# A change to a kernel

A Trainium2 kernel in Tile. Each change is traced through the code before it is run; then its result is given, and at the end why.

## The inputs

From the reference program:

~~~python
D_MODEL = 2048
BATCH = 1
SEQ = 256
DEPTH = 1
MIX_WIDTH = D_MODEL
HEAD_DIM = 128
ATTN_WIDTH = MIX_WIDTH // 2
ATTN_HEADS = ATTN_WIDTH // HEAD_DIM
POOL_WIDTH = MIX_WIDTH - ATTN_WIDTH
POOL_WINDOWS = (2, 4, 8, 16)
POOL_GROUPS = len(POOL_WINDOWS)
POOL_GROUP_WIDTH = POOL_WIDTH // POOL_GROUPS
IN_WIDTH = 3 * ATTN_WIDTH + POOL_WIDTH
MOBA_BLOCK = 256
MOBA_TOPK = 3
Q_CHUNK = 64
REL_BUCKETS = 32
REL_MAX_DIST = 1024
D_FF = 256 * ((8 * D_MODEL // 3 + 255) // 256)
CONV_WIDTH = 3
EPS = 1e-6
NEG = -1e30
kernel_name = 'hybrid_moba_pool_convffn'
_drawn_inputs = setup_inputs
def setup_inputs(seed: int = 0) -> dict:
    key = jax.random.key(seed)
    ks = jax.random.split(key, 16)
    f32 = jnp.float32
    nrm = lambda k, shape, s: jax.random.normal(k, shape, f32) * s
    return {
        'x': nrm(ks[0], (BATCH, SEQ, D_MODEL), 1.0),
        'attn_norm_g': 1.0 + nrm(ks[1], (DEPTH, D_MODEL), 0.02),
        'w_in': nrm(ks[2], (DEPTH, D_MODEL, IN_WIDTH), D_MODEL ** -0.5),
        'q_norm_g': 1.0 + nrm(ks[3], (DEPTH, HEAD_DIM), 0.02),
        'k_norm_g': 1.0 + nrm(ks[4], (DEPTH, HEAD_DIM), 0.02),
        'rel_bias': nrm(ks[5], (ATTN_HEADS, REL_BUCKETS), 0.5),
        'pool_w': nrm(ks[6], (DEPTH, POOL_GROUPS, POOL_GROUP_WIDTH, POOL_GROUP_WIDTH), POOL_GROUP_WIDTH ** -0.5),
        'pool_scale': 1.0 + nrm(ks[7], (DEPTH, POOL_WIDTH), 0.1),
        'w_out': nrm(ks[8], (DEPTH, MIX_WIDTH, D_MODEL), MIX_WIDTH ** -0.5),
        'ffn_norm_g': 1.0 + nrm(ks[9], (DEPTH, D_MODEL), 0.02),
        'w_up': nrm(ks[10], (DEPTH, D_MODEL, 2 * D_FF), D_MODEL ** -0.5),
        'conv_w': nrm(ks[11], (DEPTH, CONV_WIDTH, 2 * D_FF), CONV_WIDTH ** -0.5),
        'conv_b': nrm(ks[12], (DEPTH, 2 * D_FF), 0.01),
        'w_down': nrm(ks[13], (DEPTH, D_FF, D_MODEL), D_FF ** -0.5),
    }
def setup_inputs(seed=0):
    import zlib
    import numpy as np
    out = dict(_drawn_inputs(seed))
    spreads = {}
    factors = {'attn_norm_g': 4.403, 'q_norm_g': 8.0, 'k_norm_g': 8.0, 'ffn_norm_g': 4.177, 'conv_b': 8.0}
    for name, (base, spread) in spreads.items():
        noise = np.random.default_rng([zlib.crc32(name.encode()), seed]).standard_normal(out[name].shape)
        drawn = base * np.exp(spread * noise) if base else spread * noise
        out[name] = __import__('jax').numpy.asarray(drawn.astype(out[name].dtype))
    for name, factor in factors.items():
        out[name] = (out[name] * factor).astype(out[name].dtype)
    return out
~~~

## The kernel

This version passes the check below. Parts that the changes do not touch are left out, as marked.

~~~python
from contextlib import ExitStack
import numpy as np
import concourse.bass as bass
import concourse.tile as tile
from concourse import mybir
from concourse._compat import with_exitstack
F32 = mybir.dt.float32
F32R = mybir.dt.float32r
AF = mybir.ActivationFunctionType
OP = mybir.AluOpType
AX = mybir.AxisListType
P = 128
D = 2048
S = 256
NT = S // P
HD = 128
NH = 8
KT = D // P
DFF = 5632
NF = DFF // P
# ... lines 21 to 31 left out
C_FFN, C_PS, C_QG, C_KG, C_CW, C_CB = 0, 16, 24, 25, 26, 26 + 3 * 2 * NF
NPAR = C_CB + 2 * NF
OK = (0, 2, 4, 6, 12, 14, 8, 10)
V_TILES = [((k, 0), (k, 1)) for k in range(KT - 2)] + [((KT - 2, b), (KT - 1, b)) for b in range(2)]
THIRDS = ((0, 8), (8, 16), (16, 22))
MIXED = {8: ((0, 2, 3, 4, 5, 6), (0, 2, 3, 5, 6)), 6: ((0, 2, 3, 4), (0, 1, 2, 3))}
SETS = {8: ({2: 2, 4: 3, 5: 1, 6: 2}, {0: 3, 2: 2, 3: 1, 5: 0, 6: 1}), 6: ({2: 3, 4: 2}, {0: 1, 1: 3, 2: 0, 3: 1})}
STORED = ((0, 10, 0, 0, 0, 8), (0, 18, 0, 0, 2, 4), (0, 26, 0, 0, 4, 7), (0, 34, 0, 0, 6, 6), (0, 42, 0, 1, 0, 6), (0, 50, 0, 1, 2, 6), (1, 10, 1, 0, 0, 8), (1, 18, 1, 0, 2, 4), (1, 26, 1, 0, 4, 7), (1, 34, 1, 0, 6, 6), (1, 42, 1, 1, 0, 6), (1, 50, 1, 1, 2, 6), (2, 10, 2, 0, 0, 8), (2, 18, 2, 0, 2, 4), (2, 26, 2, 0, 4, 7), (2, 34, 2, 1, 1, 8))
HELD = (0, 4, 10)
KEPT = 12
HALVED = 2
TAIL = (10, 6)
# ... lines 44 to 51 stand in the diff
SUMS = 20
def cells(nq):
    free, out = {"c": [0, 2 * KEPT], "sx": [0, SUMS], "cl": [0, 2 * (KT - KEPT)]}, []
    for g in range(nq):
        js = SUMMED[nq]
        wants = [("hid", 3 if g < len(js) and all(js[g] in m for m in MIXED[nq]) else 4)]
# ... lines 58 to 63 left out
    assert all(tag != "cl" or nq == 8 and g >= 6 for g, parts in enumerate(out) for _, tag, _, _ in parts), out
# ... lines 65 to 73 left out
class Joined:
    def __init__(self, starts, *tiles):
        self.starts, self.tiles = starts, list(tiles)
# ... lines 77 to 85 left out
        self.tiles = tiles
# ... lines 87 to 89 left out
def layer(ctx: ExitStack, tc: tile.TileContext, xT, xtok, wts, par, rel_d, ident_d, icnt_d, out):
    nc = tc.nc
    ctx.enter_context(tc.manual_schedule())
    keep = ctx.enter_context(tc.tile_pool(name="keep", bufs=1))
    wpool = ctx.enter_context(tc.tile_pool(name="wpool", bufs=1))
    mm = ctx.enter_context(tc.tile_pool(name="mm", bufs=2, space=bass.MemoryType.PSUM))
# ... lines 96 to 98 left out
    early = ectx.enter_context(tc.tile_pool(name="early", bufs=1))
    def acc(name):
        return mm.tile([P, 2, 512], F32, name=name, tag="acc")
    def aux(name):
        return mm.tile([P, 2, 512], F32, name=name, tag="aux", bufs=1)
    def small(name):
        return sm.tile([P, 512], F32, name=name, tag="small")
    def smalls(name):
        return Banks(small(name), small(name))
    pv = keep.tile([P, NPAR], F32, name="pv")
    def col(c):
        return pv[:, c:c + 1]
    raws, wparts, shift, late = {}, {}, {}, {}
    seven, stored = {}, {}
    def raw_tile():
        return wpool.tile([P, CH], F32, name="raw", tag="raw", bufs=RAWS)
# ... lines 115 to 130 left out
    def whole(c, name):
        n, ring = rings[name]
        return ring[:, c % n * (CH + ROW) + shift.get(2 * c, 0):][:, :CH]
    held = {}
# ... lines 135 to 138 left out
        held[place] = u
        return whole(u // 2, name)[:, half * HALF:(half + 1) * HALF]
    def raw(u):
        return raws[u // 2][:, (u % 2) * HALF:(u % 2 + 1) * HALF]
    def split_piece(u, lo, n, w=None):
# ... lines 144 to 146 left out
        w = raw(u)[:, lo:lo + n] if w is None else w
        nc.scalar.activation(wh, w, AF.Copy)
        nc.vector.tensor_tensor(wl, w, wh.bitcast(F32), op=OP.subtract)
    by_halves = {2}
    def raw_of(u):
        return raw(u - 1 if u - 1 in seven else u + 1 if u in seven else u)
    def split_high(u):
        wparts[u] = wpart(u, "wh"),
        nc.scalar.activation(wparts[u][0], raw_of(u), AF.Copy)
# ... lines 156 to 183 left out
        w = late["early"] = keep.tile([P, CH], F32, name="w", tag="cl")
# ... lines 185 to 246 left out
    def k_tiles(name):
        return Joined(HELD, keep.tile([P, HELD[1], 2, S], F32R, name=name, tag="h"), k_part(name, 1), k_part(name, 2))
    def c_head(name):
        return keep.tile([P, KEPT, 2, S], F32R, name=name, tag="c")
    def c_tail(name):
        return keep.tile([P, KT - KEPT, 2, S], F32R, name=name, tag="cl")
    def c_tiles(name, tail):
        return Joined((0, KEPT), c_head(name), c_tail(tail))
    def k_part(name, i):
        return keep.tile([P, 6, 2, S], F32R, name=name, tag=f"h{i}")
    xh = k_tiles("xh")
    xboth = keep.tile([P, KEPT * 2 * S], F32, name="xboth", tag="c")
    xsq = keep.tile([P, 2, 4 * S], F32, name="xsq", tag="cl"), early.tile([P, 2, 4 * S], F32, name="xsq", tag="s0")
    ident = keep.tile([P, P], F32, name="ident")
    ones = keep.tile([P, P], F32, name="ones")
    G0 = (KT - 1) * S
    W0 = G0 + KT + S
    def xin(k):
        o = (k - 1) * S if k else G0 + KT
# ... lines 266 to 271 left out
    PAIRS = range(6, KT, 2)
    def x_high(k):
        nc.scalar.activation(xh[:, k, 0, :], xin(k), AF.Copy, scale=gain(k))
    def x_low(k):
        nc.vector.scalar_tensor_tensor(xh[:, k, 1, :], xin(k), gain(k),
                                       xh[:, k, 0, :].bitcast(F32), op0=OP.mult, op1=OP.subtract)
# ... lines 278 to 282 left out
    ps = small("ps_start")
# ... lines 284 to 296 left out
    nc.vector.tensor_scalar(xh[:, 0, 0, :], xin(0), gain(0), None, op0=OP.mult)
# ... lines 298 to 312 left out
    rel = early.tile([NH, 32], F32, name="rel")
    rsb = early.tile([NH, L], F32, name="rsb", tag="e", bufs=2)
    icnt = early.tile([P, 4, S], F32, name="icnt")
# ... lines 316 to 322 left out
    def bias_rows():
# ... lines 324 to 328 left out
        for b, ms in runs.items():
            nc.gpsimd.tensor_copy(rsb[:, ms[0]:ms[-1] + 1], rel[:, 31 - b:32 - b].to_broadcast([NH, len(ms)]))
        nc.gpsimd.dma_start(band, rsb[:, None, :].to_broadcast([NH, BAND, L]))
    def bias_tile(h0):
        t = early.tile([P, 4, S], F32, name="T", tag="T")
        for p0 in range(0, P, BAND):
            src = bass.AP(tensor=band.tensor, offset=band.offset + h0 * BAND * L + P - 1 - p0,
                          ap=[[L - 1, BAND], [BAND * L, 4], [1, S]])
            nc.gpsimd.dma_start(t[p0:p0 + BAND], src)
        return t
    def rsqrt(dst, t, n, pool, tag):
# ... lines 340 to 342 left out
        nc.scalar.activation(r, s, AF.Exp, scale=-0.5)
        nc.vector.tensor_tensor(s, r, r, op=OP.mult)
        nc.vector.scalar_tensor_tensor(s, s, -0.5, t, op0=OP.mult, op1=OP.mult)
        nc.vector.scalar_tensor_tensor(dst, s, 1.5, r, op0=OP.add, op1=OP.mult)
    def mean_sq(dst, ps):
        nc.vector.tensor_scalar(dst, ps, 1.0 / D, EPS, op0=OP.mult, op1=OP.add)
    st = {}
    few = keep.tile([P, ROW - 16], F32, name="few")
    qs = few[:, :1]
    e1 = keep.tile([P, NT], F32, name="e1")
    r1 = keep.tile([P, NT], F32, name="r1")
    rrow = keep.tile([P, S], F32, name="rrow", tag="rrow")
    xsum = early.tile([P, S], F32, name="xsum")
# ... lines 356 to 364 left out
    def stats1():
        ps = small("ps_row")
        nc.tensor.matmul(ps[:, :S], ones, xsum, start=True, stop=True)
        t = early.tile([P, S], F32, name="trow")
        mean_sq(t, ps[:, :S])
        t1 = early.tile([P, NT], F32, name="t1")
        d = early.tile([P, P], F32, name="diag")
        for h in range(NT):
            nc.vector.tensor_tensor_reduce(d, t[:, h * P:(h + 1) * P], ident, 1.0, 0.0, op0=OP.mult, op1=OP.add,
                                           accum_out=t1[:, h:h + 1])
        nc.vector.tensor_scalar(e1, t1, EPS, None, op0=OP.mult)
        rsqrt(r1, t1, NT, early, "n")
        nc.vector.tensor_scalar(qs, col(C_QG), HD ** -0.5, None, op0=OP.mult)
        st["trow"] = t
# ... lines 379 to 385 stand in the diff
        m = early.tile([P, NT * 4], F32, name="m", tag="m")
        nc.vector.tensor_reduce(m, sq, axis=AX.X, op=OP.add)
        for t in range(NT):
            nc.vector.tensor_scalar(m[:, t * 4:t * 4 + 4], m[:, t * 4:t * 4 + 4], 1.0 / HD,
# ... lines 390 to 400 stand in the diff
                nc.tensor.transpose(ps[:, o // 512, o % 512:o % 512 + P], n[:, t * 4 + h, :], ident)
        dst = early.tile([P, 4, S], F32, name=name, tag=name)
        nc.scalar.activation(dst, ps.rearrange("p a (h t) -> p (a h) t", t=S), AF.Copy, scale=gc)
        return dst
    hst = {}
    HALVES = ((0, slice(0, P)), (1, slice(P, L)))
    def scores(h, qT, kT, T):
        j = h % 4
        ps = small("ps_s")
        for t, s in HALVES:
            nc.tensor.matmul(ps[:, s], qT[:, j, t * P:(t + 1) * P], kT[:, j, :(t + 1) * P],
                             start=(t == 0), stop=True, skip_group_check=True)
        e = early.tile([P, L], F32, name="e", tag="e", bufs=2)
        mx = early.tile([P, 4], F32, name="mx", tag="mx", bufs=2)
        for t, s in HALVES:
            nc.vector.tensor_tensor_reduce(e[:, s], ps[:, s], T[:, j, (1 - t) * P:], 1.0, NEG, op0=OP.add, op1=OP.max,
                                           accum_out=mx[:, t:t + 1])
        nc.vector.tensor_scalar(mx[:, :2], mx[:, :2], -1.0, None, op0=OP.mult)
        for t, s in HALVES:
            nc.scalar.activation(e[:, s], e[:, s], AF.Exp, bias=mx[:, t:t + 1], accum_out=mx[:, 2 + t:3 + t])
        hst[h] = e, mx
    def normalise(h):
        e, mx = hst[h]
        nc.vector.reciprocal(mx[:, 2:4], mx[:, 2:4])
        for t, s in HALVES:
            nc.vector.tensor_scalar(e[:, s], e[:, s], mx[:, 2 + t:3 + t], None, op0=OP.mult)
    def probs_T(h):
        e = hst[h][0]
        ps = small("ps_eT")
        for b in range(3):
            nc.tensor.transpose(ps[:, b * P:(b + 1) * P], e[:, b * P:(b + 1) * P], ident)
        eT = early.tile([P, L], F32, name="eT", tag="eT", bufs=2)
        for t, s in ((0, slice(0, S)), (1, slice(S, L))):
            nc.scalar.activation(eT[:, s], ps[:, s], AF.Copy, scale=r1[:, t:t + 1])
        hst[h] = eT
    def head_out(h):
        eT = hst.pop(h)
        ps = aux("ps_av")[:, 0, :]
        hs = slice(h * HD, (h + 1) * HD)
        nc.tensor.matmul(ps[:, :S], v[:, 0, hs], eT[:, :S], start=True, stop=False, skip_group_check=True)
        nc.tensor.matmul(ps[:, P:S], v[:, 1, hs], eT[:, S:L], start=False, stop=True, skip_group_check=True)
        if "cat" not in st:
            st["cat"] = c_tiles("cat", "cat")
        cat = st["cat"]
        nc.scalar.activation(cat[:, h, 0, :], ps[:, :S], AF.Copy)
        nc.vector.tensor_tensor(cat[:, h, 1, :], ps[:, :S], cat[:, h, 0, :].bitcast(F32), op=OP.subtract)
    PAD = 16
    pa = [early.tile([P, 2, PAD + S], F32, name=f"pa{i}") for i in range(3)]
# ... lines 449 to 452 left out
    def halves_high(dst, ps):
        for m in each(ps):
            nc.scalar.activation(dst[:, m, :], ps[:, m, S:], AF.Copy)
# ... lines 456 to 461 left out
    def pool_window(ps, g):
        s = early.tile([P, 2, S], F32, name="pst", tag=("sq", "hn")[g % 2])
        eng = nc.gpsimd if g else nc.vector
        add_halves(s, ps)
        eng.tensor_tensor(pa[0][:, :, PAD:], s, rrow[:, None, :].to_broadcast([P, 2, S]), op=OP.mult)
# ... lines 467 to 471 left out
        eng.tensor_tensor(s, cur[:, :, PAD:], icnt[:, g:g + 1, :].to_broadcast([P, 2, S]), op=OP.mult)
        eng.tensor_tensor(s, s, pa[0][:, :, PAD:], op=OP.subtract)
        st["win", g] = s
    def pool_mixed(g):
        s = st.pop(("win", g))
        c = slice(8 + 2 * g, 10 + 2 * g)
        nc.scalar.activation(st["cat"][:, c, 0, :], s, AF.Copy)
        nc.vector.tensor_tensor(st["cat"][:, c, 1, :], s, st["cat"][:, c, 0, :].bitcast(F32), op=OP.subtract)
    def pool_half(u, g0):
        wh, wl = wparts.pop(u)
        cat = st["cat"]
        for i in range(2):
            g = g0 - i
            if g == 1:
                ps = [small("ps_pool")[:, :S] for m in range(2)]
            else:
                t = (aux if g == 2 else acc)("ps_pool")
# ... lines 489 to 493 left out
            st["pool", i] = ps
        for i in range(2):
            g, ps = g0 - i, st.pop(("pool", i))
            parts = [(8 + 2 * g + m, ps[m], col(C_PS + 2 * g + m)) for m in range(2)]
            for k, src, gc in parts:
                nc.scalar.activation(cat[:, k, 0, :], src, AF.Copy, scale=gc)
            for k, src, gc in parts:
                nc.vector.scalar_tensor_tensor(cat[:, k, 1, :], src, gc, cat[:, k, 0, :].bitcast(F32),
                                               op0=OP.mult, op1=OP.subtract)
    pending, now = {}, [0]
    XK, XT = range(0, KT, 4), range(0, KT, 2)
    steps, hooks = [], []
    def tok_block(act, ks, post, alloc=acc):
        box, runs = {}, []
        for i, k0 in enumerate(ks):
            def run(u, i=i, k0=k0):
                if i == 0:
                    box["ps"] = alloc("ps_tok")
                last = i == len(ks) - 1
                tok_half(u, act(), k0, box["ps"], i == 0, last)
                if last:
                    post(box["ps"])
            runs.append([run])
        return runs
    def v_blocks():
        box, runs = {}, []
# ... lines 520 to 526 stand in the diff
                    if k == KT - 1:
                        v_evac(box["ps"][b], b)
            runs.append([run])
        return runs
    def feat_block(act, post, alloc=acc):
        box, runs = {}, []
        for i, k0 in enumerate(XK):
            def run(u, i=i, k0=k0):
                if i == 0:
                    box["ps"] = alloc("ps_feat")
                feat_half(u, act(), k0, box["ps"], i == 0, i == 3)
                if i == 3:
                    post(box["ps"])
# ... lines 540 to 542 left out
    def after(u, f):
        hooks.append((u, f))
    def seven_tiles(pool, i):
        s = pool.tile([P, 3072], F32R, name=f"s{i}", tag={2: "h2", 3: "h1"}.get(i, f"s{i}"))
# ... lines 547 to 549 left out
        late["s"][0] = seven_tiles(late["pool"], 0)
    def open_temps(down):
        if "ctx" in late:
            late["ctx"].close()
        late["ctx"] = ExitStack()
        late["temps"] = late["ctx"].enter_context(tc.tile_pool(name="temps", bufs=1))
# ... lines 556 to 565 stand in the diff
        late["pool"] = pool
        late["x2"] = pool.tile([P, NT, D], F32, name="x2")
        nc.sync.dma_start(late["x2"], xtok)
        sx = late["sums_of"] = pool.tile([P, SUMS, 2, P], F32R, name="sx")
        late["sx"] = [sx[:, 4 * i:4 * i + 4] for i in range(len(OUT_MIXED))]
        late["s"] = [seven_tiles(pool, 0), None, None, None]
        open_temps(False)
        late["ss"] = few[:, 8:16].rearrange("p (t b) -> p t b", t=NT)
    def add_to_x2(ps, b, t, c=slice(0, 512)):
# ... lines 575 to 577 left out
    def residual(ps, b):
        for t in range(NT):
# ... lines 580 to 585 left out
    def x2_T(b):
# ... lines 587 to 589 left out
        ps = (smalls if b else aux)("ps_x2T")
        for f in range(4):
            for t in range(NT):
# ... lines 593 to 596 left out
        for f in range(4):
            k = 4 * b + f
            nc.scalar.activation(dst[:, k, 0, :], x2T[f], AF.Copy, scale=col(C_FFN + k))
        for f in range(4):
            k = 4 * b + f
            nc.vector.scalar_tensor_tensor(dst[:, k, 1, :], x2T[f], col(C_FFN + k),
                                           dst[:, k, 0, :].bitcast(F32), op0=OP.mult, op1=OP.subtract)
    def stats2():
        ms, r = few[:, 16:16 + NT], few[:, 20:20 + NT]
        nc.vector.tensor_reduce(ms, late["ss"], axis=AX.X, op=OP.add)
        mean_sq(ms, ms)
        rsqrt(r, ms, NT, None, "n2")
        late["dg"] = late["temps"].tile([P, NT, P], F32, name="dg", tag="fs", bufs=2)
        for t in range(NT):
            nc.vector.tensor_scalar(late["dg"][:, t, :], ident, r[:, t:t + 1], None, op0=OP.mult)
    def more_sets():
        for i in (2, 3):
            late["s"][i] = seven_tiles(keep, i)
# ... lines 615 to 621 left out
    def row2():
        late["rrow"] = keep.tile([P, S], F32, name="rrow2", tag="rrow")
        ps = small("ps_row")
# ... lines 625 to 631 left out
    def conv(ps, f0_, which, then):
        pool = late["temps"]
        u = pool.tile([P, 2, S], F32, name="fs", tag="fs", bufs=2)
        cw = [[col(C_CW + i * 2 * NF + f0_ + m) for i in range(3)] for m in range(2)]
        made = []
        halves_high(u, ps)
        def scaled():
            halves_low(u, ps)
            nc.vector.tensor_tensor(u, u, late["rrow"][:, None, :].to_broadcast([P, 2, S]), op=OP.mult)
        def taps():
# ... lines 642 to 650 left out
            for m in range(2):
                nc.scalar.activation(y[:, m, :], u[:, m, :], AF.Identity, scale=cw[m][2], bias=col(C_CB + f0_ + m))
                nc.scalar.activation(a[:, m, :], u[:, m, :], AF.Copy, scale=cw[m][1])
            for m in range(2):
                nc.scalar.activation(u[:, m, :], u[:, m, :], AF.Copy, scale=cw[m][0])
            made.extend((y, a))
        def added():
            y = made[0]
            for d, a in enumerate((made[1], u), 1):
# ... lines 660 to 669 left out
    def value(ps, g, j):
        if j == 0:
            late["hid"], late["sx"] = [], []
            late["cells"] = {"c": keep.tile([P, 2 * KEPT, 2, P], F32R, name="hid", tag="c"), "sx": late["sums_of"]}
        mixed = j in late["mixed"]
        for kind, tag, c, n in CELLS[late["nq"]][j]:
            if tag not in late["cells"]:
                late["cells"][tag] = keep.tile([P, 2 * (KT - KEPT), 2, P], F32R, name="hid", tag=tag)
            late[kind].append(late["cells"][tag][:, c:c + n])
        hid = late["hid"][j]
        n = hid.shape[1]
        def then(y):
            nc.vector.tensor_tensor(y, y, late["gate"], op=OP.mult)
            if mixed:
                token_sums(y)
            cells = y.rearrange("p k (t n) -> p (k t) n", n=P)[:, :n]
            later(1, lambda: nc.scalar.activation(hid[:, :, 0, :], cells, AF.Copy))
            later(2, lambda: nc.vector.tensor_tensor(hid[:, :, 1, :], cells, hid[:, :, 0, :].bitcast(F32),
                                                     op=OP.subtract))
            if mixed:
                later(2, lambda: sums_split(j, part=0))
                later(3, lambda: sums_split(j, part=1))
        conv(ps, NF + 2 * g, 1, then)
    def token_sums(y, s=None):
        eng = nc.gpsimd if "mixed" in late else nc.vector
# ... lines 695 to 697 left out
        for n, (a, b, op) in enumerate(((a21, a22, OP.add), (s[:, 0, :], a11, OP.subtract), (a11, a21, OP.subtract),
                                        (a12, s[:, 1, :], OP.subtract))):
            eng.tensor_tensor(s[:, n, :], a, b, op=op)
    def sums_split(i, s=None, part=None):
        sx, s = late["sx"], late["sums"] if s is None else s
        if part != 1:
            nc.scalar.activation(sx[i][:, :, 0, :], s, AF.Copy)
        if part != 0:
            nc.vector.tensor_tensor(sx[i][:, :, 1, :], s, sx[i][:, :, 0, :].bitcast(F32), op=OP.subtract)
# ... lines 707 to 713 stand in the diff
    def mixed_sums(k):
        cat = st["cat"].bitcast(F32)
        y = late["temps"].tile([P, 2, S], F32, name="fs", tag="fs", bufs=2)
        nc.vector.tensor_tensor(y, cat[:, k:k + 2, 0, :], cat[:, k:k + 2, 1, :], op=OP.add)
        token_sums(y)
    def triple(ps, act, w, first, last, skip=False):
        for n, (a, i) in enumerate(((0, 0), (1, 0), (0, 1))):
            nc.tensor.matmul(ps, act[a], w[i], start=(first and n == 0), stop=(last and n == 2), skip_group_check=skip)
    def down_pair(bp, nq, final, kind="down"):
        box, runs = {}, []
        mixed, sets, summed = MIXED[nq][bp], SETS[nq][bp], SUMMED[nq]
        order = ORDER[nq]
        mixer, heads = kind == "mixer", kind == "heads"
# ... lines 727 to 733 stand in the diff
        def hid(j, h, t):
            k = order[j]
            if kind == "down":
                return [late["hid"][k][:, 2 * (1 - h) + t, a, :] for a in range(2)]
            act = xh if heads else st["cat"]
            return [act[:, k + 1 - h, a, t * P:(t + 1) * P] for a in range(2)]
        def sums(i, n):
            return [late["sx"][i][:, n, a, :] for a in range(2)]
        def bank(t, b):
            return box["tok"][t][:, b, :]
# ... lines 744 to 754 stand in the diff
                t13, (s1, s4) = wparts.pop(u + 1), late["s"][seven[u]]
                triple(box["p5"], sums(i, 0), part(t13, 0), first, last)
                triple(box["p7"], sums(i, 2), part(t13, 1), first, last)
                triple(box["aux"][:, 0, :], hid(j, 0, 0), s1, first, last)
                triple(box["aux"][:, 1, :], sums(i, 1), part(s4, 0), first, last)
            else:
                b2, s4 = wparts.pop(u - 1), late["s"][seven[u - 1]][1]
                triple(bank(0, 1), sums(i, 3), part(b2, 0), j == 0, False, end)
                triple(bank(0, 0), hid(j, 1, 0), part(b2, 1), j == 0, False, end)
                triple(bank(1, 0), hid(j, 1, 1), part(s4, 1), j == 0, False, end)
        def quad(u, j, h):
            w = wparts.pop(u)
            closes = j == nq - 1 and h == 1
# ... lines 768 to 780 stand in the diff
            nc.vector.tensor_tensor(x2, src, x2, op=OP.add)
            return lambda: nc.sync.dma_start(out[:, t, cols_], x2)
        def last_quad(us, j):
            ws = [wparts.pop(u) for u in us]
            full = slice(0, 512)
            add_out(1, 1, full, bank(1, 1))
            ends = [small("ps_end")[:, :256] for _ in range(2)]
            pieces = [(t, b, full, bank(t, b), False) for t, b in ((0, 0), (0, 1), (1, 0))]
            pieces += [(1, 1, slice(256 * i, 256 * i + 256), ends[i], True) for i in range(2)]
            for t, b, c, ps, first in pieces:
                for h, w in enumerate(ws):
                    w = [p[:, c] for p in part(w, b if h == 0 else 1 - b)]
                    for n, (a, i) in enumerate(((0, 0), (1, 0), (0, 1))):
                        nc.tensor.matmul(ps, hid(j, h, t)[a], w[i], start=(first and h == 0 and n == 0),
                                         stop=(h == 1 and n == 2), skip_group_check=True)
                if t or b:
                    stores = [add_out(t, i, c, bank(t, i)) for i in range(2)] if t == 0 else [add_out(t, b, c, ps)]
# ... lines 798 to 801 left out
        def add_part(n):
            x2 = late["x2"][:, :, 1024 * bp:1024 * (bp + 1)]
            pa_, p7 = box["aux"], box["p7"]
            if apart and n < 4:
                if n == 0:
                    box["st"] = keep.tile([P, 2, 1024], F32, name="st", tag="h")
                    s = box["st"][:, 0, :]
                    nc.scalar.activation(s[:, :512], pa_[:, 0, :], AF.Copy)
                    nc.vector.tensor_tensor(s[:, 512:], pa_[:, 1, :], s[:, :512], op=OP.add)
                    add_by_dma(x2[:, 0, :], s)
                elif n == 1:
                    s = box["st"][:, 1, :512]
                    nc.vector.tensor_tensor(s, p7, box["st"][:, 0, 512:], op=OP.add)
                    for b in range(2):
                        add_by_dma(x2[:, 1, 512 * b:512 * (b + 1)], s)
            elif n in (0, 2):
                if n and behind:
                    s = box["st"][:, 512:1024]
                else:
                    s = late["pool"].tile([P, 4, P], F32, name="s", tag="s").rearrange("p a n -> p (a n)")
                    nc.scalar.activation(s, p7 if n else pa_[:, 0, :], AF.Copy)
# ... lines 823 to 825 left out
            elif n == 3:
                x = x2[:, 1, :].rearrange("p (b n) -> p b n", n=512)
                nc.vector.tensor_tensor(x, pa_[:, 1:2, :].to_broadcast([P, 2, 512]), x, op=OP.add)
            else:
                x, p5 = x2[:, :, 512:], box["st"][:, :512] if behind else box["p5"]
                nc.vector.tensor_tensor(x, p5[:, None, :].to_broadcast([P, 2, 512]), x, op=OP.add)
        def new_st():
            box["st"] = late["pool"].tile([P, 3072], F32, name="st", tag="s0")
        def save_parts():
            new_st()
            for i, p in enumerate((box["p5"], box["p7"])):
                nc.scalar.activation(box["st"][:, 512 * i:512 * i + 512], p, AF.Copy)
# ... lines 838 to 844 stand in the diff
            elif n == 1:
                k, q = box["raw"]
# ... lines 847 to 856 stand in the diff
                return
            x2 = late["x2"][:, :, 1024 * bp:1024 * (bp + 1)]
            for t in range(NT):
                if mixer:
                    nc.vector.tensor_tensor(x2[:, t, :], box["tok"][t].rearrange("p b n -> p (b n)"), x2[:, t, :],
                                            op=OP.add)
                    continue
                if apart:
                    if t == 0:
                        box["st"] = keep.tile([P, 2, 1024], F32, name="st", tag="cl")
                    st_ = box["st"][:, t, :]
                else:
                    if t == 0 and not behind:
                        new_st()
                    st_ = box["st"][:, 1024 * (t + 1):1024 * (t + 2)]
                nc.scalar.activation(st_, box["tok"][t].rearrange("p b n -> p (b n)"), AF.Copy)
                add_by_dma(x2[:, t, :], st_)
            if apart:
                for t in range(NT):
                    nc.gpsimd.dma_start(out[:, t, 1024 * bp:1024 * (bp + 1)], x2[:, t, :])
            elif not mixer and not behind:
                new_set()
        end = final and bp == 1
        apart = final and bp == 0
        behind = kind == "down" and bp == 1 and not final
        for j in range(nq):
            for h in range(2):
                at = 2 * j + h
                def run(u, j=j, h=h, at=at):
                    if j in mixed:
                        quad_sums(u, j, h)
                    elif end and j == nq - 1:
# ... lines 889 to 892 left out
                run.seven = sets.get(j, 0) if j in mixed and h == 0 else None
                acts = [run]
                if behind and at == s_end + 1:
                    acts.append(save_parts)
                for i, n in enumerate(() if behind else range(2) if heads else (4, 0, 1) if apart else (4, 0, 1, 2, 3) if mixer else range(5)):
                    if at == s_end + 1 + (i * (rest - 1) // 5 if end else 0):
                        acts.append(lambda n=n: (head_parts if heads else add_part)(n))
                        run.adds = not end
                if at == 2 * nq - 1 and not end:
                    acts.append(lambda: close(0))
                    run.closes = True
                    run.adds = True
                runs.append(acts)
        if behind:
            for n, u in enumerate((3, 4, 6, 6, 7)):
                after(len(steps) + 2 * nq + u, lambda n=n: add_part(n))
            after(len(steps) + 2 * nq + 8, new_set)
        return runs
# ... lines 911 to 924 stand in the diff
        after(len(steps) + (2 if g else 0), lambda g=g: pool_mixed(g))
    assert AHEAD not in PAIRS
    for a, u in enumerate((2, 4, 7, 10)):
        after(u, lambda a=a: square(a))
    after(5, lambda: add_squares(0, squares(1, 0, 4 * S), 4 * S))
    after(8, lambda: add_squares(0, squares(2, 0, 4 * S), 4 * S))
    after(11, lambda: (add_squares(0, squares(3, 0, 4 * S), 4 * S), add_squares(0, squares(0, 2 * S, 4 * S), 2 * S),
                       nc.vector.tensor_tensor(xsum, squares(0, 0, S), squares(0, S, 2 * S), op=OP.add), head_sums()))
    after(10, load_consts)
    after(18, stats1)
    after(44, lambda: rsqrt(rrow, st["trow"], S, early, "w"))
# ... lines 936 to 956 stand in the diff
        if b == 0:
            steps.insert(o0 + 2, [lambda u: pool_half(u, 3)])
            steps.insert(o0 + 5, [lambda u: pool_half(u, 1)])
    after(o0 + 3, open_late)
    after(o0 + 11, lambda: x2_T(0))
    for i, j in enumerate(OUT_MIXED):
        after(o0 + 6 + 2 * i, lambda j=j: mixed_sums(OUT_ORDER[j]))
        after(o0 + 7 + 2 * i, lambda i=i: sums_split(i))
    after(len(steps) - 1, lambda: open_temps(True))
    steps += down_pair(1, 8, False, "mixer")
    f0 = len(steps)
# ... lines 968 to 970 left out
    after(f0 - 1, lambda: [square_sum(b, t) for t in range(NT) for b in (2, 3)])
# ... lines 972 to 977 left out
    for n, (g0, g1) in enumerate(THIRDS):
        nq = g1 - g0
        third.append((len(steps), nq))
        after(len(steps), lambda nq=g1 - g0: late.update(mixed=range(len(SUMMED[nq])), nq=nq))
        for g in range(g0, g1):
            one = feat_block(lambda: late["h"], lambda ps, g=g: gate(ps, g),
                             acc if g > g0 else smalls if n else aux)
            two = feat_block(lambda: late["h"], lambda ps, g=g, j=g - g0: value(ps, g, j))
            steps += one + two if g else [step for both in zip(one, two) for step in both]
        steps[-1][0].adds = True
        after(len(steps) + 4, lambda: open_temps(True))
        after(len(steps), more_sets)
        for bp in range(2):
            steps += down_pair(bp, nq, n == len(THIRDS) - 1)
        if n < len(THIRDS) - 1:
            for i in range(2):
                after(len(steps) - TAIL[i], lambda i=i: tail_load(i + 1))
        after(len(steps) - 1, lambda n=n: open_temps(False) if n < len(THIRDS) - 1 else late["ctx"].close())
    for n, at, m, b, j, ahead in STORED:
        at += third[n][0]
        u0, nq = third[m]
        u = u0 + 8 * nq + b * 2 * nq + 2 * j
        after(at - 1, lambda: both(late["s"][0][0], late["early"][:, :512], low=False))
        after(at, early_sums)
        after(at + 2, lambda: last_sums(late["early"], late["t13"]))
        after(at + 3, lambda: both(late["s"][0][1], late["early"][:, 1024:], low=False))
        after(at + 4, lambda: only_low(late["s"][0][1], late["early"][:, 1024:]))
        after(at + 1, lambda c=u // 2: early_store(c, 0))
        after(at + 5, lambda c=u // 2: early_store(c, 1))
        after(u - ahead, lambda c=u // 2, i=SETS[nq][b].get(j, 0): load_set(c, i))
    for n, at, m, b, j, ahead in STORED:
        u0, nq = third[m]
        after(third[n][0] + at - 4, lambda c=(u0 + 8 * nq + b * 2 * nq + 2 * j) // 2: early_load(c))
    for u, f in hooks:
        steps[u].append(f)
    n = len(steps)
    assert n == 2 * wts.shape[0], (n, wts.shape)
    shift.update((u, getattr(steps[u][0], "shift", 0)) for u in range(n))
    seven.update((u, i) for u, i in ((u, getattr(steps[u][0], "seven", None)) for u in range(n)) if i is not None)
    def has(u, what):
        return u < n and getattr(steps[u][0], what, False)
    def step(u):
        now[0] = u
        run, *acts = steps[u]
# ... lines 1022 to 1024 left out
    for u in range(n):
# ... lines 1026 to 1029 left out
        sums = u in seven or u - 1 in seven or (ahead - 1 in seven and has(u, "closes")) or has(u, "adds")
# ... lines 1031 to 1050 left out
def chunks(w_in, pool_w, w_out, w_up, w_down):
    def tok(w, c0, ks):
        return [w[k * P:(k + 2) * P, c0:c0 + 512].reshape(2, P, 512).transpose(1, 0, 2).reshape(P, HALF) for k in ks]
    def feat(w, c0, ks=range(0, KT, 4)):
        return [w[k * P:(k + 4) * P, c0:c0 + 256].reshape(4, P, 256).transpose(1, 0, 2).reshape(P, HALF) for k in ks]
    def halves(w, c0, ks):
        both = []
        for k in ks:
            top, low = (w[i * P:(i + 1) * P, c0:c0 + 1024] for i in (k + 1, k))
            both += [top, np.concatenate([low[:, 512:], low[:, :512]], axis=1)]
        return both
# ... lines 1062 to 1070 stand in the diff
    pw = feat(pool_w[::-1].reshape(4 * 256, 256), 0, (0, 4))
    out += [*o[:2], pw[0], *o[2:4], pw[1], *o[4:]]
    out += tok(w_out, 512, OK)
    out += halves(w_out, 1024, OUT_ORDER)
    for g0, g1 in THIRDS:
        for g in range(g0, g1):
            one, two = feat(w_up, 256 * g), feat(w_up, DFF + 256 * g)
            out += one + two if g else [w for both in zip(one, two) for w in both]
        for c0 in range(0, D, 1024):
            out += halves(w_down, c0, [2 * (g0 + g) for g in ORDER[g1 - g0]])
    return np.stack([np.concatenate(out[i:i + 2], axis=1) for i in range(0, len(out), 2)])
def kernel(x, attn_norm_g, w_in, q_norm_g, k_norm_g, rel_bias, pool_w, pool_scale,
# ... lines 1083 to 1085 left out
    x, w_in, pool_w, w_out, w_up, w_down = (np.asarray(a)[0] for a in (x, w_in, pool_w, w_out, w_up, w_down))
    def cols(a):
        a = np.asarray(a)[0]
        return a.reshape(-1, P).T
    par = np.concatenate([cols(ffn_norm_g), cols(pool_scale), cols(q_norm_g),
                          cols(k_norm_g), cols(conv_w), cols(conv_b)], axis=1)
    icnt = np.zeros((P, 4, S), np.float32)
    for g, w in enumerate(WINDOWS):
        icnt[:, g, :] = np.float32(1.0) / np.minimum(np.arange(S) + 1, w).astype(np.float32)
    tokens = x.T.reshape(KT, P, S)
    arrays = {
        "xT": np.concatenate([*tokens[1:], cols(attn_norm_g), tokens[0], w_in[:P, 2048:2560]], axis=1),
        "xtok": x.reshape(NT, P, D).transpose(1, 0, 2),
        "wts": chunks(w_in, pool_w, w_out, w_up, w_down),
        "par": par,
        "rel": np.asarray(rel_bias)[:, ::-1],
        "ident": np.eye(P, dtype=np.float32),
        "icnt": icnt,
    }
    arrays = {f"in_{k}": np.ascontiguousarray(a) for k, a in arrays.items()}
# ... lines 1106 to 1108 left out
    out = nc.dram_tensor("out", (P, NT, D), F32, kind="ExternalOutput").ap()
# ... lines 1110 to 1112 left out
    return np.ascontiguousarray(r.results[0]["out"].transpose(1, 0, 2)).reshape(1, S, D)
~~~

## The check

Each version is built for the chip and then run in the instruction-level simulator with its race detector on. The run must end, and the outputs must be finite and agree with the reference within bounds. A version can fail by a data race, a semaphore race, a deadlock, NaN or inf, wrong values, a read of memory that it has not written, or a refusal by the build. The simulator fills memory that was never written with NaN and refuses most reads of bytes that still belong to an earlier tile. Tile gives a tile its slot at its first write; tiles of one tag take their slots in the order in which the code first writes them, while other ready work may be reordered; a deadlock over slots is found when the kernel is built.

## Change 1, to the kernel above

~~~diff
--- before.py
+++ after.py
@@ -44,8 +44,9 @@
 SUMMED = {n: sorted(set(a + b)) for n, (a, b) in MIXED.items()}
 OUT_MIXED = (1, 2, 4, 5)
 OUT_SETS = {2: 1, 5: 1}
-HEADS_MIXED = (3, 5, 6)
-HEADS_SETS = {3: 1, 6: 1}
+HEADS_MIXED = (3, 5, 6), (2, 3, 5)
+HEADS_SETS = {3: 1, 6: 1}, {2: 1, 3: 0, 5: 1}
+HEADS_ORDER = range(0, KT, 2), (0, 2, 6, 10, 4, 12, 8, 14)
 OUT_ORDER = (12, 14, 0, 2, 8, 4, 6, 10)
 ORDER = {n: [js.index(j) if j in js else len(js) + j - sum(i < j for i in js) for j in range(n)]
          for n, js in SUMMED.items()}
@@ -379,7 +380,7 @@
     v = early.tile([P, NT, NH * HD], F32, name="v")
     def v_evac(ps, b):
         nc.scalar.activation(v[:, :, b * 512:(b + 1) * 512], ps, AF.Copy)
-    def head_norm(ps, name, pool=early, tag="hn"):
+    def head_norm(ps):
         sq = early.tile([P, NT * 4, HD], F32, name="sq", tag="sq")
         psv = ps.rearrange("p t (h d) -> p (t h) d", d=HD)
         nc.scalar.activation(sq, psv, AF.Square)
@@ -390,11 +391,9 @@
                                     e1[:, t:t + 1], op0=OP.mult, op1=OP.add)
         r = early.tile([P, NT * 4], F32, name="hr", tag="hr")
         rsqrt(r, m, NT * 4, early, "h")
-        n = pool.tile([P, NT * 4, HD], F32, name=name, tag=tag)
-        nc.vector.tensor_tensor(n, psv, r[:, :, None].to_broadcast([P, NT * 4, HD]), op=OP.mult)
-        return n
-    def head_T(n, gc, name):
-        ps = acc("ps_T")
+        nc.vector.tensor_tensor(psv, psv, r[:, :, None].to_broadcast([P, NT * 4, HD]), op=OP.mult)
+        return psv
+    def head_T(n, gc, name, ps):
         for h in range(4):
             for t in range(NT):
                 o = h * S + t * P
@@ -520,7 +519,7 @@
         for i, tiles in enumerate(V_TILES):
             def run(u, i=i, tiles=tiles):
                 if i == 0:
-                    box["ps"] = [acc("ps_v") for b in range(2)]
+                    box["ps"] = [acc("ps_v") for b in range(2)][::-1]
                 w = wparts.pop(u)
                 for j, (k, b) in enumerate(tiles):
                     tok_tile([p[:, j * 512:(j + 1) * 512] for p in w], xh, k, box["ps"][b], k == 0, k == KT - 1)
@@ -556,10 +555,10 @@
         if down:
             late["s"][1] = seven_tiles(late["temps"], 1)
     def open_heads():
-        hs = keep.tile([P, 3 + len(HEADS_MIXED), 1024], F32R, name="hs", tag="c")
+        hs = keep.tile([P, 3 + len(HEADS_MIXED[0]), 1024], F32R, name="hs", tag="c")
         late["s"] = [seven_tiles(early, 0), [[hs[:, 0, :512], hs[:, 0, 512:]], [hs[:, 1, :], hs[:, 2, :]]]]
         late["sx"] = [hs[:, 3 + i, :].rearrange("p (n a t) -> p n a t", n=4, a=2)
-                      for i in range(len(HEADS_MIXED))]
+                      for i in range(len(HEADS_MIXED[0]))]
     def open_late():
         ectx.close()
         pool = ctx.enter_context(tc.tile_pool(name="late", bufs=1))
@@ -707,7 +706,7 @@
     def head_sums():
         hn, sq = early.tile([P, 2, 4, P], F32, name="s", tag="hn"), early.tile([P, 4, P], F32, name="s", tag="sq")
         late["heads"] = hn[:, 0], hn[:, 1], sq
-        for j, s in zip(HEADS_MIXED, late["heads"]):
+        for j, s in zip(HEADS_MIXED[0], late["heads"]):
             for k in (2 * j, 2 * j + 1):
                 nc.scalar.activation(xin(k), xin(k), AF.Copy, scale=gain(k))
             token_sums(xboth[:, (2 * j - 1) * S:(2 * j + 1) * S].rearrange("p (k n) -> p k n", n=S), s)
@@ -727,7 +726,8 @@
         if mixer:
             mixed, sets, summed, order = OUT_MIXED, OUT_SETS, OUT_MIXED, OUT_ORDER
         if heads:
-            mixed, sets, summed, order = HEADS_MIXED, HEADS_SETS, HEADS_MIXED, XT
+            mixed, sets, order = HEADS_MIXED[bp], HEADS_SETS[bp], HEADS_ORDER[bp]
+            summed = mixed
         normal = next(j for j in range(nq) if j not in mixed) if mixed[0] == 0 else None
         s_end = 2 * mixed[-1] + 1
         rest = 2 * nq - 1 - s_end
@@ -744,11 +744,15 @@
         def part(w, c):
             return [p[:, 512 * c:512 * (c + 1)] for p in w]
         def banks():
+            if heads and bp == 0:
+                box["aux"] = acc("ps_p")
             box["tok"] = [(aux if heads and t == 0 else acc)("ps_down") for t in range(NT)]
         def quad_sums(u, j, h):
             first, last, i = j == mixed[0], j == mixed[-1], summed.index(j)
             if first and h == 0:
-                box["aux"], box["p5"], box["p7"] = (acc if heads else aux)("ps_p"), small("ps_p5"), small("ps_p7")
+                if "aux" not in box:
+                    box["aux"] = (acc if heads else aux)("ps_p")
+                box["p5"], box["p7"] = small("ps_p5"), small("ps_p7")
             if j == 0 and h == 0:
                 banks()
             if h == 0:
@@ -768,13 +772,17 @@
             fresh = h == 0 and j == 0
             if fresh:
                 banks()
-            for n, (a, i) in enumerate(((0, 0), (1, 0), (0, 1))):
-                for t in range(NT):
-                    for b in range(2):
-                        nc.tensor.matmul(bank(t, b), hid(j, h, t)[a], part(w, b if h == 0 else 1 - b)[i],
-                                         start=(n == 0 and h == 0 and (fresh or j == normal and t == b == 1)),
-                                         stop=(closes and n == 2),
-                                         skip_group_check=end)
+            passes = list(enumerate(((0, 0), (1, 0), (0, 1))))
+            if heads and (fresh or closes):
+                turns = [(p, t) for t in ((1, 0) if bp else (0, 1)) for p in passes]
+            else:
+                turns = [(p, t) for p in passes for t in range(NT)]
+            for (n, (a, i)), t in turns:
+                for b in range(2):
+                    nc.tensor.matmul(bank(t, b), hid(j, h, t)[a], part(w, b if h == 0 else 1 - b)[i],
+                                     start=(n == 0 and h == 0 and (fresh or j == normal and t == b == 1)),
+                                     stop=(closes and n == 2),
+                                     skip_group_check=end)
         def add_out(t, b, c, src):
             cols_ = slice((2 * bp + b) * 512 + c.start, (2 * bp + b) * 512 + c.stop)
             x2 = late["x2"][:, t, cols_]
@@ -838,7 +846,11 @@
         def head_parts(n):
             pa_, p5, p7 = box["aux"], box["p5"], box["p7"]
             if n == 0:
-                box["raw"] = k, q = [early.tile([P, NT, 512], F32, name=t + "raw", tag=t + "T") for t in "kq"]
+                if bp:
+                    r = early.tile([P, 2, NT, 512], F32, name="kqraw", tag="s0")
+                    box["raw"] = k, q = r[:, 0], r[:, 1]
+                else:
+                    box["raw"] = k, q = [early.tile([P, NT, 512], F32, name=t + "raw", tag=t + "T") for t in "kq"]
                 nc.scalar.activation(k[:, 0, :], pa_[:, 0, :], AF.Copy)
                 nc.vector.tensor_tensor(q[:, 0, :], pa_[:, 1, :], k[:, 0, :], op=OP.add)
                 nc.vector.tensor_tensor(k[:, 1, :], p7, q[:, 0, :], op=OP.add)
@@ -847,10 +859,11 @@
                 nc.vector.tensor_tensor(q[:, 1, :], p5, k[:, 1, :], op=OP.add)
                 nc.vector.tensor_tensor(q[:, 0, :], p5, q[:, 0, :], op=OP.add)
         def heads_end():
-            for b, raw_ in enumerate(box["raw"]):
-                for t in range(NT):
+            for t in (1, 0) if bp else (0, 1):
+                for b, raw_ in enumerate(box["raw"]):
                     nc.vector.tensor_tensor(raw_[:, t, :], bank(t, b), raw_[:, t, :], op=OP.add)
-            st["k", 0], st["qraw"] = head_norm(box["raw"][0], "kn"), box["raw"][1]
+            st["k", bp], st["q", bp] = head_norm(box["raw"][0]), box["raw"][1]
+            st["ps", bp] = box["aux"]
         def close(u):
             if heads:
                 heads_end()
@@ -911,14 +924,11 @@
     steps += v_blocks()
     h0 = len(steps)
     after(12, open_heads)
-    st["k", 0, "end"] = st["q", 0, "end"] = h0 + 15
-    for i in range(len(HEADS_MIXED)):
+    for i in range(len(HEADS_MIXED[0])):
         after(12 + i, lambda i=i: sums_split(i, late["heads"][i], 0))
         after(13 + i, lambda i=i: sums_split(i, late["heads"][i], 1))
-    steps += down_pair(0, 8, False, "heads")
-    for nm in ("k", "q"):
-        st[nm, 1, "end"] = len(steps) + 7
-        steps += tok_block(lambda: xh, XT, lambda ps, nm=nm: st.__setitem__((nm, 1), head_norm(ps, nm + "n")))
+    for b in range(2):
+        steps += down_pair(b, 8, False, "heads")
     pool0 = len(steps)
     for g in (3, 2, 1, 0):
         steps += feat_block(lambda: xh, lambda ps, g=g: pool_window(ps, g))
@@ -936,21 +946,22 @@
     after(15, load_late)
     after(24, bias_rows)
     after(28, lambda: st.__setitem__(("T", 0), bias_tile(0)))
+    def heads_T(nm, b):
+        st[nm + "T", b] = head_T(st[nm, b], qs if nm == "q" else col(C_KG), nm + "T", acc("ps_T") if b else st["ps", 0])
     for b in range(2):
-        for nm, gc in (("k", col(C_KG)), ("q", qs)):
-            after(st[nm, b, "end"] + {("k", 0): 3, ("q", 0): 6, ("k", 1): 5}.get((nm, b), 2), lambda nm=nm, b=b, gc=gc: st.__setitem__(
-                (nm + "T", b), head_T(st[nm, b], gc, nm + "T")))
-        at = st["q", b, "end"] + (3 if b else 7)
-        if b == 0:
-            after(at - 6, lambda: st.__setitem__(("q", 0), head_norm(st["qraw"], "qn", keep, "c")))
+        e = h0 + 16 * b + 15
+        kT, qT, at, apart = ((8, 9, 11, 2), (2, 5, 7, 2))[b]
+        after(e + 1, lambda b=b: st.__setitem__(("q", b), head_norm(st["q", b])))
+        after(e + kT, lambda b=b: heads_T("k", b))
+        after(e + qT, lambda b=b: heads_T("q", b))
         for j in range(4):
-            h, u = 4 * b + j, at + 2 * j
+            h, u = 4 * b + j, e + at + apart * j
             after(u, lambda h=h, b=b: scores(h, st["qT", b], st["kT", b], st["T", b]))
             after(u + 1, lambda h=h: normalise(h))
             after(u + 3, lambda h=h: probs_T(h))
             after(u + 5, lambda h=h: head_out(h))
         if b == 0:
-            after(at + 7, lambda: st.__setitem__(("T", 1), bias_tile(4)))
+            after(e + at + 3 * apart + 1, lambda: st.__setitem__(("T", 1), bias_tile(4)))
     o0 = len(steps)
     for b in range(2):
         steps += tok_block(lambda: st["cat"], OK, lambda ps, b=b: residual(ps, b), smalls if b else acc)
@@ -1062,9 +1073,8 @@
     out = []
     for tiles in V_TILES:
         out.append(np.concatenate([w_in[k * P:(k + 1) * P, 2048 + 512 * b:2560 + 512 * b] for k, b in tiles], axis=1))
-    out += halves(np.concatenate([w_in[:, 1024:1536], w_in[:, :512]], axis=1), 0, range(0, KT, 2))
-    for c0 in (1536, 512):
-        out += tok(w_in, c0, range(0, KT, 2))
+    for c0, ks in zip((0, 512), HEADS_ORDER):
+        out += halves(np.concatenate([w_in[:, 1024 + c0:1536 + c0], w_in[:, c0:c0 + 512]], axis=1), 0, ks)
     for g in (3, 2, 1, 0):
         out += feat(w_in, 3072 + 256 * g)
     o = tok(w_out, 0, OK)
~~~

### Trace

1. Hunks in order.
   - `HEADS_MIXED`, `HEADS_SETS` and `HEADS_ORDER` become per-pair tables.
   - `head_norm` writes its result over its own input. `head_T` takes a PSUM tile as an argument.
   - `v_blocks` reverses its list of two `acc` tiles.
   - `open_heads` and `head_sums` index `[0]` (SBUF tags `c`, `hn`, `sq`).
   - `down_pair` picks tables by `bp`. `banks()` creates `box["aux"]` from tag `acc` for heads `bp == 0`, and `quad_sums` creates it only if missing.
   - `quad` reorders the first and last heads matmuls by token tile.
   - `head_parts` puts the second raw pair in early tag `s0`. `heads_end` stores `st["k", bp]`, `st["q", bp]` and `st["ps", bp]`.
   - Two heads `down_pair` calls replace one call plus two `tok_block`s.
   - New hook offsets place transposes and attention; weights are reordered in `chunks`.

2. Tables against weights. Pair 0 mixes j 3, 5, 6, with first rows k 6, 10, 12. Pair 1 order is (0, 2, 6, 10, 4, 12, 8, 14); its mixed j 2, 3, 5 also give k 6, 10, 12. `summed = mixed`, so `summed.index(j)` gives 0, 1, 2, matching the three sums prepared from `HEADS_MIXED[0]`. `chunks` zips the same orders with K columns 1024 + c0 and Q columns c0. Values line up: first trip k = 0, middle j = 3 with k = 10, last k = 14.

3. Does the reordered `quad` break accumulation? For `fresh`, each bank's first matmul is still its n = 0 matmul, carrying `start`; other passes follow with start False. `normal` is None, since `mixed[0]` is 3 or 2. Closing matmuls carry `stop` at n = 2 per bank. The Trainium skill's PSUM page says the first-matmul flag clears one bank's written-bits, and each `bank(t, b)` is a 512-float bank. Order between banks is immaterial.

4. In-place `head_norm`: `psv` is now a view of an SBUF raw tile written by `head_parts` and `heads_end`. The square read and in-place multiply are ordered by Tile's dependency tracking, and the broadcast operand `r` comes from SBUF. Pair 0's kraw (tag `kT`, 1024 floats) is read by transposes before `dst` of the same tag is first written. This closes.

5. Pair 1's `kqraw` takes 2 × 2 × 512 = 2048 floats in tag `s0`. The earlier tenant is `seven_tiles(early, 0)`, 3072 floats, used by pair 1 through `HEADS_SETS[1][3] = 0`: steps 6 and 7 of the pair. `head_parts(0)` runs at step `s_end + 1` = 2·5 + 1 + 1 = 12. No later printed heads step reads set 0, and the tenant is not larger. This closes.

6. PSUM tag `acc` over the two pairs. `mm` has `bufs=2`, so two `acc` slots of two banks. Let e = h0 + 15, the last step of pair 0; pair 1 occupies e+1 to e+16.
   - In pair 0 at j = 0, `tok[0]` is from `aux` and `tok[1]` from `acc`, taking the slot of whichever v tile is evacuated first. Reversing the v list leaves the first writes in b = 0, b = 1 order.
   - `ps_p` of pair 0 is first written at j = 3 and takes the other slot. Both v tiles are evacuated before h0.
   - At e, `heads_end` reads `tok[1]` for the last time. Its slot is free.
   - At e+1, pair 1's fresh `quad` writes its `tok[1]`, taking that slot and holding it to its own close at e+16.

7. When does pair 0's `ps_p` let go? `heads_end` saves `st["ps", bp] = box["aux"]`, and `heads_T` for b = 0 passes `st["ps", 0]` to `head_T`. The offsets are `((8, 9, 11, 2), (2, 5, 7, 2))[b]`, so for b = 0 the k transposes are hooked at e+8 and q's at e+9. Those write and read the old `ps_p`. Its last accessor is the q copy after e+9.

8. When does pair 1 want another `acc` tile? Its `box` is new, `bp` is 1, so `banks()` makes no `aux`. In `quad_sums`, `first` means j = `mixed[0]` = 2. There `"aux" not in box` holds and `(acc if heads else aux)("ps_p")` is created. With h = 0 the printed line `triple(box["aux"][:, 0, :], hid(j, 0, 0), s1, first, last)` writes it. That is pair step 2·2 + 0 = 4, step e+5.

9. At e+5, then, the live `acc` tiles are pair 1's `tok[1]` (until e+16) and pair 0's `ps_p` (until e+9), and a third asks for a slot out of two. Could the scheduler run the e+8 transposes first? They are TensorE instructions written after the e+5 matmuls; the kernel enters `tc.manual_schedule()`, and the Trainium skill's TensorE page says matmuls start and complete in program order. The e+5 matmul waits for a release that needs the e+8 and e+9 transposes behind it. Could `tok[1]` release instead? It is accumulated until the closing quad at e+16, later still. The cycle stands.

10. Tag `small` is a second check. PSUM has 8 banks; `acc` takes 4 and `aux` 2, leaving at most 2 for `small`. Pair 1's `p5` and `p7` are written from e+5 and last read by `head_parts` at pair step 12, e+13. Scores for head 0 are hooked at e+11 and ask for `small("ps_s")`. Both slots are still owned, and on TensorE the scores precede the sums' remaining matmul at step e+12 (j = 5, h = 1: step 11), though only `p5` and `p7`'s later readers matter for release. `p7` and `p5` finish their triples at j = 5, h = 0, step e+11, and their readers are VectorE `head_parts` at e+13. Those first read `pa_`, whose last matmuls also belong to j = 5, h = 0. VectorE, however, is a strict FIFO, and the score's `tensor_tensor_reduce` at e+11 precedes `head_parts` at e+13. It waits for `ps_s`, which waits for `p5` or `p7`, which wait for VectorE behind it: another cycle.

11. Later attention: `head_out(0)` at e+16 wants `aux`, held by pair 1's `tok[0]` until the close at e+16. Whether the hook follows the close inside that step lies in left-out lines, and it is not needed.

12. Weighing: tables, flags and `s0` reuse close. Two slot cycles do not: `acc` at e+5 on every schedule, then `small` at e+11. Each needs a tile's release that waits for work behind a waiting instruction, on the same engine or through another. The build should stop on the `acc` cycle, before any value is computed. The forecast is a deadlock over PSUM slots. What remains uncertain is the left-out stepping loop, which the printed code suggests runs steps in order.

Verdict before the run: it deadlocks (chance of passing: 6 in 100).

### Result

The version deadlocked.

~~~text
DeadlockException: Deadlock detected!
Tile T_1260 (needed by I-1261, InstDMACopy from kernel.py::338) is waiting for a slot of tag 'T' (without tag= or offset=, a tile's tag is its name) of pool 'early' (bufs=1); all of that tag's slots are held by T_721.
Tile ps_p_888 (needed by I-897, InstMatmult from kernel.py::720) is waiting for a slot of tag 'acc' of pool 'mm' (bufs=2); all of that tag's slots are held by ps_down_809, ps_p_482.
Tile raw_939 (needed by I-940, InstDMACopy from kernel.py::128) is waiting for a slot of tag 'raw' (without tag= or offset=, a tile's tag is its name) of pool 'wpool' (bufs=4); all of that tag's slots are held by raw_762, raw_806, raw_860, raw_905.
If the tiles on a line above must be live at the same time, raise bufs= for their tag or give some of them another tag.
  line 1120, in kernel: with tile.TileContext(nc) as tc:
~~~

## Trying a fix

Step 9 names this cycle: `ps_p_888` is pair 1's request at e+5, `ps_down_809` its `tok[1]`, `ps_p_482` pair 0's tile awaiting the e+8 and e+9 transposes. Step 10's `small` cycle is hidden behind it. The offset tuple sets both, so it is mended there.

~~~diff
--- before.py
+++ after.py
@@ -951,5 +951,5 @@
     for b in range(2):
         e = h0 + 16 * b + 15
-        kT, qT, at, apart = ((8, 9, 11, 2), (2, 5, 7, 2))[b]
+        kT, qT, at, apart = ((3, 4, 13, 2), (4, 5, 7, 2))[b]
         after(e + 1, lambda b=b: st.__setitem__(("q", b), head_norm(st["q", b])))
         after(e + kT, lambda b=b: heads_T("k", b))
~~~

Transposes at e+3 and e+4 release `ps_p` before e+5; scores at e+13 follow the reads of `p5` and `p7`. Head 3's scores move to e+19, so pair 1's k transposes move to e+20, after the last use of tag `kT`. Head 3's `e` is read at e+22, before head 4 at e+23. The first `cat` write at e+18 precedes `pool_mixed` at e+23. Left-out stepping lines remain the risk. Chance of passing: 83 in 100.

The patched version passed the check.

The run confirms that the patched version builds and passes; it was not run on a chip. The patch cures the fault. No run moved the transposes and left the scores at e+11, so the `small` cycle is not proven by a run. Pair 0's scores, the load of the second bias tile and pair 1's k transposes come two steps later.

## Why change 1 failed

The deciding rule comes from the code and the message: two slots cannot hold three live tiles when the releases stand behind the third tile's first write on TensorE. Before the change `head_T` drew its own `acc("ps_T")` and read it out in the same call, and the second heads were plain `tok_block`s, so no sums tile was kept for transposes while another pair drew from the tag.

On a chip. The build stops while the instructions are being ordered, so no program exists and nothing reaches a chip.

The trace in hindsight. The forecast was right, and steps 6 to 9 decided it.

Step 10's `small` cycle is not shown by a run, since the message lists no `small` tile. It holds on the printed order. The patched version lacks it: scores start at e+13, hooked behind `head_parts` in the same step.

Step 11 is right that the lines which call the hooks are left out; the printed `steps[u].append(f)` puts them after the close, and after `head_parts`, in the step's list. The result settles step 12's doubt about the stepping loop only as far as the `acc` cycle.

To carry over. When a change keeps a tile alive longer, and later code draws from the same tag, count the live tiles at each first write against `bufs`. Where all slots are held, check that at least one release does not wait, on the same engine or through another, for work behind that write.
